# A change to a kernel

A Trainium2 kernel in raw Bass. Each change is traced through the code before it is run; then its result is given, and at the end why.

## The inputs

From the reference program:

~~~python
D_MODEL = 1024
BATCH = 1
SEQ = 256
DEPTH = 2
N_EVEN = (DEPTH + 1) // 2
N_ODD = DEPTH // 2
RMS_EPS = 1e-6
DA_HEADS = 4
DA_HEAD_DIM = 64
DA_V_DIM = 2 * DA_HEAD_DIM
DA_QK_WIDTH = 2 * DA_HEADS * DA_HEAD_DIM
DA_V_WIDTH = DA_HEADS * DA_V_DIM
Q_BLOCK = 128
ROPE_THETA = 500000.0
ROT_DIM = DA_HEAD_DIM // 4
SUBLN_EPS = 1e-5
SC_WIDTH = 512
SC_GROUPS = 8
SC_KERNEL = 3
EVEN_IN_WIDTH = 2 * DA_QK_WIDTH + DA_V_WIDTH + 3 * SC_WIDTH
EVEN_MIX_WIDTH = DA_V_WIDTH + SC_WIDTH
DN_HEADS = 8
DN_HEAD_DIM = 128
DN_WIDTH = DN_HEADS * DN_HEAD_DIM
DN_CONV = 4
DN_CHUNK = 64
ODD_IN_WIDTH = 4 * DN_WIDTH + 2 * DN_HEADS
D_FF = 3584
N_EXPERTS = 8
TOP_K = 2
EXPERT_D_FF = 3584
MOE_BLOCK = 256
PLE_DIM = 256
kernel_name = "hybrid_diffattn_shortconv_gdn_moe_trunk"
~~~

The reference program's inputs, by name, type and shape:

~~~text
x: float32 [1, 256, 1024]
p: float32 [2, 1, 256, 256]
positions: int32 [1, 256]
ln_mix: float32 [2, 1024]
ln_ffn: float32 [2, 1024]
ln_ple: float32 [2, 1024]
ln_final: float32 [1024]
w_in_even: float32 [1, 1024, 3072]
w_out_even: float32 [1, 1024, 1024]
lam_q1: float32 [1, 64]
lam_k1: float32 [1, 64]
lam_q2: float32 [1, 64]
lam_k2: float32 [1, 64]
subln_gain: float32 [1, 128]
conv_w_short: float32 [1, 3, 512]
w_in_odd: float32 [1, 1024, 4112]
conv_w_qkv: float32 [1, 4, 3072]
a_log: float32 [1, 8]
dt_bias: float32 [1, 8]
onorm_gain: float32 [1, 128]
w_out_odd: float32 [1, 1024, 1024]
w1_dense: float32 [1, 1024, 3584]
w3_dense: float32 [1, 1024, 3584]
w2_dense: float32 [1, 3584, 1024]
w_router: float32 [1, 1024, 8]
w1_moe: float32 [1, 8, 1024, 3584]
w3_moe: float32 [1, 8, 1024, 3584]
w2_moe: float32 [1, 8, 3584, 1024]
w_ple_gate: float32 [2, 1024, 1024]
w_ple_proj: float32 [2, 256, 1024]
~~~

## The kernel

This version passes the check below. Parts that the changes do not touch are left out, as marked.

~~~python
import math
from contextlib import ExitStack
import numpy as np
import concourse.bass as bass
from concourse import mybir
F32 = mybir.dt.float32
F32R = mybir.dt.float32r
I32 = mybir.dt.int32
ALU = mybir.AluOpType
ACT = mybir.ActivationFunctionType
AX = mybir.AxisListType.X
P = 128
SEQ = 256
D = 1024
NT = SEQ // P
KC = D // P
# ... lines 17 to 24 left out
LAM0 = 0.8 - 0.6 * math.exp(0.0)
SC_TAPS = 3
DN_TAPS = 4
HEADS_D = 8
QKV_CHUNKS = 3 * HEADS_D
# ... lines 30 to 34 left out
PIECE = 2048
RAW = 6
SPLIT = 3
# ... lines 38 to 48 left out
C_ID, C_UP, C_ONE, C_IOTA, C_LEV = 0, 128, 256, 384, 512
# ... lines 50 to 85 left out
    at = np.arange(HALF)
# ... lines 87 to 125 left out
def trunk(nc, a, out):
    ctx = ExitStack()
    with ctx:
# ... lines 129 to 132 left out
        raw = sb("raw", [P, RAW, PIECE])
        w_hi = sb("w_hi", [P, SPLIT, PIECE], F32R)
        w_lo = sb("w_lo", [P, SPLIT, PIECE], F32R)
        x_both = sb("x_both", [P, 2 * KC * SEQ], F32R)
        h = sb("h", [P, NT, D])
        hn = sb("hn", [P, NT, D])
        con = sb("con", [P, C_W])
        wba = sb("wba", [P, KC, 2 * HEADS_D])
        wrt = sb("wrt", [P, KC, NE])
        with ExitStack() as place:
            wba_s = place.enter_context(nc.sbuf_tensor("wba_s", [P, KC, 4 * HEADS_D], F32R))
        s4 = sb("s4", [P, SEQ])
        wrt_s = sb("wrt_s", [P, KC, 2 * NE], F32R)
# ... lines 146 to 149 left out
        gT = sb("gT", [P, 62])
        cwT = sb("cwT", [P, DN_TAPS * QKV_CHUNKS])
# ... lines 152 to 185 left out
        NBC = NE + MAX_OVER + 3
        ps = ctx.enter_context(nc.psum_tensor("ps", [P, 8, 512], F32))
        xs_both = x_both[:, :].rearrange("p (k u s) -> p k u s", k=KC, u=2)
        xs_hi, xs_lo = xs_both[:, :, 0, :], xs_both[:, :, 1, :]
        ident = con[:, C_ID:C_ID + P]
# ... lines 191 to 196 stand in the diff
            return ap.unsqueeze(1).broadcast_to([P, n, ap.shape[-1]])
        def along(ap, n):
            return ap.unsqueeze(2).broadcast_to([P, ap.shape[-1], n])
        def level_mask(l):
            return con[:, C_LEV + l * HALF:C_LEV + (l + 1) * HALF]
# ... lines 202 to 217 left out
        G_MIX, G_FFN, G_PLE, G_SUB, G_ON, G_CW = 0, 16, 32, 48, 49, 50
        GAIN_AT = [G_MIX, G_FFN, G_PLE, G_MIX + KC, G_FFN + KC, G_PLE + KC]
# ... lines 220 to 222 left out
        qkT = ar.take(KC, SEQ)
# ... lines 224 to 231 left out
        rows1 = ar.take(P)
        rows2 = ar.take(P)
# ... lines 234 to 243 left out
        with ExitStack() as place:
            rx_both = place.enter_context(nc.sbuf_tensor("rx_both", [P, 2 * KC * SEQ], F32R))
# ... lines 246 to 249 left out
        sgm, pp = hn, hn
# ... lines 251 to 255 left out
        xg_hi, xg_lo = xs_hi, xs_lo
# ... lines 257 to 259 left out
        rx = rx_both[:, :].rearrange("p (k u s) -> p k u s", k=KC, u=2)
# ... lines 261 to 305 left out
        GM = raw[:, RAW_ODD + 1, :].rearrange("p (t h s) -> p t h s", **by_tok)
        XT = GM
        LT, LO = (raw[:, RAW_ODD, u * NT * HEADS_D * HALF:(u + 1) * NT * HEADS_D * HALF].rearrange(
# ... lines 309 to 317 left out
        zs = hn
# ... lines 319 to 321 left out
        SIDE = [("l2", i) for i in range(2)] + [("lo", 0), ("lo", 1)]
# ... lines 323 to 326 left out
        hi_rdy, lo_rdy = sem("hi_rdy"), sem("lo_rdy")
# ... lines 328 to 336 left out
        n_std, n_hn, n_ps, n_hi, n_lo = (sem(x) for x in ("n_std", "n_hn", "n_ps", "n_hi", "n_lo"))
        eps_set, st_ps, st_sb = sem("eps_set"), sem("st_ps"), sem("st_sb")
# ... lines 339 to 370 left out
        m_hhi, m_hlo, m_y0, m_yhi, m_slot_ps, m_slot = (sem(x) for x in (
            "m_hhi", "m_hlo", "m_y0", "m_yhi", "m_slot_ps", "m_slot"))
        half_done, ss_first, ss_eps, rs_rdy, small_sb, pp_sb, gt_ps = (sem(x) for x in (
            "half_done", "ss_first", "ss_eps", "rs_rdy", "small_sb", "pp_sb", "gt_ps"))
        act_part, dve_part = sem("act_part"), sem("dve_part")
# ... lines 376 to 381 stand in the diff
        LAST_BANK = (7, 4)
        G_BANK = (0, 1, 6, 7)
        RC_BANK = (4, 5, 6, 3)
        CONV_BANK = (2, 6, 7, 6, 7, 6)
        def part_k(w, j, half):
# ... lines 387 to 391 left out
        def split_of(n, width):
            return tuple(w[:, n % SPLIT, :].rearrange("p (k n) -> p k n", n=width) for w in (w_hi, w_lo))
# ... lines 394 to 407 left out
        rows_ln = [
            (rows1[0:16, :], a["ln_mix"].rearrange("i (k p) -> (i k) p", p=P)),
            (rows1[16:32, :], a["ln_ffn"].rearrange("i (k p) -> (i k) p", p=P)),
            (rows1[32:48, :], a["ln_ple"].rearrange("i (k p) -> (i k) p", p=P)),
        ]
        rows_short = [
            (rows1[48:49, :], a["subln_gain"]),
            (rows1[49:50, :], a["onorm_gain"]),
            (rows1[50:62, :], a["conv_w_short"].rearrange("o j (m p) -> (o j m) p", p=P)),
            (rows2[0:96, :], a["conv_w_qkv"].rearrange("o j (m p) -> (o j m) p", p=P)),
# ... lines 418 to 421 left out
        def _(sp):
            def put(slot, src):
                dst = raw[:, slot, 0:src.shape[1] * src.shape[2]].rearrange("p (k n) -> p k n", n=src.shape[2])
                sp.dma_start(dst, src).then_inc(raw_in[slot], 16)
# ... lines 426 to 437 left out
            sp.dma_start(h[:, 0, :], x_v[:, 0, :]).then_inc(x_in[0], 16)
            sp.dma_start(h[:, 1, :], x_v[:, 1, :]).then_inc(x_in[1], 16)
            for dst, src in rows_short:
                sp.dma_start(dst, src).then_inc(rows_in, 16)
            sp.dma_start(raw[:, 0, 0:1024].rearrange("p (k n) -> p k n", n=512), static[0][:, 0:2, :]).then_inc(first_in, 16)
            sp.dma_start(raw[:, 0, 1024:PIECE].rearrange("p (k n) -> p k n", n=512), static[0][:, 2:4, :]).then_inc(raw_in[0], 16)
            for n, src in enumerate(static):
                if n == 0:
                    continue
                if n == 4:
                    for dst, at in small:
                        sp.dma_start(dst, at, allow_slow_non_contiguous=True).then_inc(small_in, 16)
                if n >= RAW:
                    sp.wait_ge(lo_rdy, raw_free(n))
                if n == P_PROJ_O:
                    sp.wait_ge(u_ps, 4)
# ... lines 454 to 464 left out
            for i in range(PER_PAIR):
                sp.wait_ge(lo_rdy, raw_free(P_MOE + i) if i < RAW else P_MOE + i - RAW + 1)
                if i == RAW_ODD:
                    sp.wait_ge(od_sb, 4)
                put(i % RAW, expert_piece(MOE_ORDER[i][1] // FJ, i))
            for b in range(1, PLAIN):
                for i in range(PER_PAIR):
                    sp.wait_ge(lo_rdy, b * PER_PAIR + (P_MOE + i - RAW + 1))
                    put(i % RAW, expert_piece(2 * b + MOE_ORDER[i][1] // FJ, i))
            sp.wait_ge(tab_rdy, 1)
            extras = sp.value_load(blk_i[0:1, 15:16], min_val=NE // 2 - PLAIN, max_val=(NE + MAX_OVER + 1) // 2 - PLAIN)
            npair = Turn(extras, PLAIN)
            with sp.Fori(0, extras) as extra:
                b = Turn(extra, PLAIN)
                e = [sp.value_load(blk_i[0:1, bass.ds(b * 2 + u, 1)], min_val=0, max_val=NE - 1) for u in range(2)]
                for i in range(PER_PAIR):
                    sp.wait_ge(lo_rdy, b * PER_PAIR + (P_MOE + i - RAW + 1))
                    put(i % RAW, expert_piece(e[MOE_ORDER[i][1] // FJ], i))
            for i, src in enumerate(gate_w[1]):
                sp.wait_ge(lo_rdy, npair * PER_PAIR + (P_MOE + i - RAW + 1))
                put(i % RAW, src)
            out_v = out.rearrange("o (t p) d -> p (o t) d", p=P)
# ... lines 487 to 493 stand in the diff
        def _(pe):
            def split_wait(n):
                pe.wait_ge(lo_rdy, n + 1)
            def product(acc, lhs, rhs, first, final):
# ... lines 498 to 501 left out
            def first(norm, k):
                if norm is not None:
                    pe.wait_ge(n_lo, KC * norm + k + 1)
# ... lines 505 to 518 left out
            def channels_out(bank, n, norm=None):
                wh, wl = split_of(n, SEQ)
                for c in range(2):
                    for k in range(KC):
                        if c == 0:
                            first(norm, k)
                        last = product(ps[:, bank, c * SEQ:(c + 1) * SEQ],
                                       (wh[:, k, c * P:(c + 1) * P], wl[:, k, c * P:(c + 1) * P]),
                                       (xs_hi[:, k, :], xs_lo[:, k, :]), k == 0, k == KC - 1)
                last.then_inc(piece_used, 1)
            def both_tokens_out(banks, n, norm=None):
                for half in range(2):
                    split_wait(n + half)
                    tokens_out(banks, (xs_hi, xs_lo), n + half, half, norm=norm)
            def turn(bank, src, done):
                for c in range(4):
                    last = pe.transpose(ps[:, bank, c * P:(c + 1) * P], src[:, c * P:(c + 1) * P], ident)
                last.then_inc(done, 1)
            def turn_h(n, half, tiles=(0, 1)):
                for t in tiles:
                    for k in range(4):
                        at = (k % 2) * SEQ + t * P
                        chunk = slice((4 * half + k) * P, (4 * half + k + 1) * P)
                        last = pe.transpose(ps[:, N_BANKS[n][2 * half + k // 2], at:at + P], h[:, t, chunk], ident)
                        if t == NT - 1 and k % 2:
                            last.then_inc(n_ps, 1)
            def norm_x(n, tiles=range(NT)):
# ... lines 546 to 575 stand in the diff
            pe.wait_ge(qkv_sb, 4)
            for b in range(4):
                for c in (2 * b, 2 * b + 1):
                    for t in range(NT):
                        at = (c % 2) * SEQ + t * P
                        last = pe.transpose(ps[:, 4 + b, at:at + P], qk[:, t, c * P:(c + 1) * P], ident)
# ... lines 582 to 601 left out
            def mix_out(j, half):
                n = P_OUT_E + 2 * (1 - half) + j
                split_wait(n)
                tokens_out((2 * j, 2 * j + 1), (xs_hi, xs_lo), n, half, opening=1, ready_k=conv_half if half else None)
# ... lines 606 to 613 left out
            for hd in range(HEADS_A):
# ... lines 615 to 617 left out
                for kt in range(NT):
                    for t in range(NT):
                        at = kt * SEQ + t * P
                        last = pe.transpose(ps[:, 4, at:at + P], adf[:, hd % 2, t, kt * P:(kt + 1) * P], ident)
# ... lines 622 to 639 left out
            for b in range(2):
                for hd in (2 * b, 2 * b + 1):
                    for t in range(NT):
                        at = (hd % 2) * SEQ + t * P
                        last = pe.transpose(ps[:, 4 + b, at:at + P], oat[:, t, hd, :], ident)
# ... lines 645 to 650 left out
            for t in range(NT):
                for k in range(4):
                    xk = tuple(v[:, k, t * P:(t + 1) * P] for v in (xs_hi, xs_lo))
# ... lines 654 to 659 left out
            def turn_p(i, bank):
                pe.wait_ge(p_in, 16 + 32 * i)
                for c in range(2):
                    for t in range(NT):
                        last = pe.transpose(ps[:, bank, c * SEQ + t * P:c * SEQ + (t + 1) * P],
                                            p_tok[:, t, c * P:(c + 1) * P], ident)
                last.then_inc(pT_ps, 1)
            def hidden(m, s, norm=None):
# ... lines 668 to 672 left out
                for c in range(2):
                    for k in range(KC):
                        if c == 0:
                            first(norm, k)
                        at = x_at(1, k)
                        pe.matmul(ps[:, 2 * m + c, :], wh[:, k, c * P:(c + 1) * P],
                                  x_both[:, at * 2 * SEQ:(at + 1) * 2 * SEQ], start=(k == 0), stop=False)
                    for k in range(KC):
                        last = pe.matmul(ps[:, 2 * m + c, 0:SEQ], wl[:, k, c * P:(c + 1) * P], xs_hi[:, x_at(1, k), :],
                                         start=False, stop=(k == KC - 1))
# ... lines 683 to 685 left out
            def hidden_part(c, ks):
                for k in ks:
                    first(1, k)
                    at = x_at(1, k)
                    pe.matmul(ps[:, c, :], wh[:, k, c * P:(c + 1) * P],
                              x_both[:, at * 2 * SEQ:(at + 1) * 2 * SEQ], start=(k == 0), stop=False)
                    last = pe.matmul(ps[:, c, 0:SEQ], wl[:, k, c * P:(c + 1) * P], xs_hi[:, at, :],
                                     start=False, stop=(k == KC - 1))
# ... lines 694 to 700 left out
            hidden_part(0, range(4, KC))
            hidden_part(1, range(4, KC)).then_inc(piece_used, 1)
            def root_rows(n, bank):
                for t in range(NT):
                    last = pe.matmul(ps[:, bank, t * P:(t + 1) * P], rstd[:, n, t:t + 1].broadcast_to([P, P]), ident,
# ... lines 706 to 710 left out
            for s in range(HALF_FJ):
# ... lines 712 to 720 left out
                for half in range(2):
                    for c in range(2):
                        for t in range(NT):
                            at = c * SEQ + t * P
                            cut = slice(half * 512, (half + 1) * 512)
                            last = product(ps[:, 4 + 2 * t + half, :],
                                           (g_hi[:, s % 2, at:at + P], g_lo[:, s % 2, at:at + P]),
                                           (wh[:, c, cut], wl[:, c, cut]),
# ... lines 729 to 732 left out
            def proj(n, c, j, t, bank):
                wh, wl = split_of(n, D)
                tok, cut = slice(t * P, (t + 1) * P), slice(j * 512, (j + 1) * 512)
                return product(ps[:, bank, :], (p_hi[:, c, tok], p_lo[:, c, tok]), (wh[:, c, cut], wl[:, c, cut]),
# ... lines 737 to 927 left out
            qkv_part(0, 1, range(KC)).then_inc(piece_used, 1)
# ... lines 929 to 933 left out
            qkv_part(1, 1, range(KC)).then_inc(piece_used, 1)
# ... lines 935 to 1091 left out
            pe.wait_ge(n_lo, KC * 4 + 4)
# ... lines 1093 to 1147 left out
            def scatter(done):
                for half in range(2):
                    pe.wait_ge(m_ysb, done + (half + 1))
                    cut = slice(half * 512, (half + 1) * 512)
                    for t in range(NT):
                        tok = slice(t * P, (t + 1) * P)
                        pe.matmul(ps[:, 2 + 4 * t + half, :], selT[:, tok], y_hi[:, cut], start=True, stop=False)
                        pe.matmul(ps[:, 2 + 4 * t + half, :], selT[:, tok], y_lo[:, cut],
                                  start=False, stop=True).then_inc(m_sc, 1)
            pe.wait_ge(m_hlo, 2 * NT)
            pe.wait_ge(n_lo, KC * 5)
# ... lines 1159 to 1162 left out
            def pair(b, opening, own, following):
                def ready(i):
                    pe.wait_ge(lo_rdy, b * PER_PAIR + (P_MOE + i + 1))
# ... lines 1166 to 1175 left out
                def slots_out(u):
                    for t in range(NT):
                        last = pe.transpose(ps[:, 6, t * P:(t + 1) * P], sel[:, t, u * P:(u + 1) * P].bitcast(F32),
                                            ident)
                    last.then_inc(m_sT_ps, 1)
                def down(s, parts=(0, 1)):
                    for part in parts:
# ... lines 1183 to 1185 left out
                        for half in range(2):
                            for c in range(2):
                                at = (2 * part + c) * P
                                cut = slice(half * 512, (half + 1) * 512)
                                last = product(ps[:, 4 + half, :],
                                               (g_hi[:, s % 2, at:at + P], g_lo[:, s % 2, at:at + P]),
                                               (wh[:, c, cut], wl[:, c, cut]), s % FJ == 0 and part == 0 and c == 0,
# ... lines 1193 to 1211 left out
                for s in range(STEPS):
# ... lines 1213 to 1220 left out
                    elif following:
# ... lines 1222 to 1241 left out
            for b in range(PLAIN):
                pair(b, b == 0, False, b < PLAIN - 1)
# ... lines 1244 to 1246 left out
            with pe.Fori(0, extras) as extra:
                b = Turn(extra, PLAIN)
                pair(b, False, True, False)
# ... lines 1250 to 1253 left out
            for j, half, t in ((0, 0, 0), (0, 0, 1), (0, 1, 0), (0, 1, 1), (1, 0, 0), (1, 1, 0)):
                i = 2 * j + half
                if t == 0:
                    pe.wait_ge(lo_rdy, npair * PER_PAIR + (P_MOE + i + 1))
                wh, wl = split_of(i, 512) if i < SPLIT else (
                    w.rearrange("p (k n) -> p k n", n=512) for w in (last_hi, last_lo))
                for k in range(4):
                    if t == 0 and j == 0:
                        pe.wait_ge(n_lo, KC * 5 + 4 * half + k + 1)
                    xk = tuple(v[:, 4 * half + k, t * P:(t + 1) * P] for v in (xs_hi, xs_lo))
# ... lines 1264 to 1267 left out
            for bank, cut in zip(LAST_BANK, (slice(0, SEQ), slice(SEQ, 512))):
                for half in range(2):
                    wh, wl = split_of(2, 512) if half == 0 else (
                        w.rearrange("p (k n) -> p k n", n=512) for w in (last_hi, last_lo))
                    for k in range(4):
                        xk = tuple(v[:, 4 * half + k, P:2 * P] for v in (xs_hi, xs_lo))
                        last = product(ps[:, bank, cut], xk, (wh[:, k, cut], wl[:, k, cut]),
# ... lines 1275 to 1277 left out
        def _(act):
            count = [0]
            def link(ins):
                count[0] += 1
                ins.then_inc(act_link, 1)
                act.wait_ge(act_link, count[0])
            def split(n, slot, used, landed):
# ... lines 1285 to 1287 left out
                act.activation(w_hi[:, n % SPLIT, :], raw[:, slot, :], ACT.Copy).then_inc(hi_rdy, 1)
# ... lines 1289 to 1296 left out
            def norm_std(n, h_wait):
                load_table(ACT.Sqrt)
                for t in range(NT):
                    h_wait(t)
                    link(act.activation(hn[:, t, :], h[:, t, :], ACT.Square, accum_out=ssq[:, n, t:t + 1]))
                    act.activation(std[:, n, t:t + 1], ssq[:, n, t:t + 1], ACT.Sqrt, scale=1.0 / D,
                                   bias=eps6[:, 0:1]).then_inc(n_std, 1)
            def h_is(n):
                return lambda t: act.wait_ge(h_ready, H_AT[n][t])
# ... lines 1306 to 1312 stand in the diff
                                     accum_out=ssh[:, n - 1, t, half:half + 1])
                if half == 0:
                    ins.then_inc(ss_first, 1)
                    act.wait_ge(ss_first, NT * (n - 1) + t + 1)
                else:
# ... lines 1318 to 1327 left out
            def part_hi(n, part):
                if n == 0 and part == 0:
                    act.wait_ge(first_in, 16)
                else:
                    act.wait_ge(raw_in[RAW_SLOT[n]], 16)
# ... lines 1333 to 1339 stand in the diff
            part_hi(1, 0)
# ... lines 1341 to 1346 stand in the diff
            act.activation(lame[:, :], lamd[:, :], ACT.Exp).then_inc(cs_lam, 1)
            for n in range(2):
                splits(P_QKV_E + 2 * n + 3)
                act.wait_ge(piece_used, P_QKV_E + 2 * n + 2)
                for t in range(NT):
                    act.activation(qk[:, t, n * 512:(n + 1) * 512], ps[:, 4 + 2 * n + t, :], ACT.Copy).then_inc(qkv_sb, 1)
            splits(P_QKV_E + 7)
            act.wait_ge(piece_used, P_QKV_E + 6)
            for t in range(NT):
                act.activation(vt[:, t, :], ps[:, t, :], ACT.Copy).then_inc(v_sb, 1)
            act.wait_ge(small_in, SMALL_IN)
            act.activation(wba_hi[:, :, :], wba[:, :, :], ACT.Copy).then_inc(small_hi, 1)
            act.activation(wrt_hi[:, :, :], wrt[:, :, :], ACT.Copy).then_inc(small_hi, 1)
            for b in range(2):
                act.wait_ge(qkT_ps, b + 1)
                act.activation(qkT[:, 2 * b:2 * b + 2, :], ps[:, 4 + b, :].rearrange("p (c s) -> p c s", c=2),
                               ACT.Copy).then_inc(qkT_sb, 1)
            splits(P_CONV_E + 2)
            def c_first(m):
                act.wait_ge(piece_used, P_CONV_E + m + 1)
                act.activation(cT[:, 2 * m:2 * m + 2, :], ps[:, CONV_BANK[m], :].rearrange("p (c s) -> p c s", c=2),
                               ACT.Copy).then_inc(c_sb, 1)
# ... lines 1369 to 1374 left out
            def probs_in(hd):
# ... lines 1376 to 1378 left out
                act.activation(aTt[:, hd % 2, :, :], ps[:, 4, :].rearrange("p (k s) -> p k s", k=NT),
                               ACT.Copy).then_inc(aT_sb, 1)
            def heads_in(hd):
                act.wait_ge(av_ps, hd + 1)
                act.activation(oat[:, :, hd, :], ps[:, 5, 0:SEQ].rearrange("p (t v) -> p t v", t=NT), ACT.Copy).then_inc(o_sb, 1)
# ... lines 1384 to 1389 left out
            def sc_first(m):
                act.wait_ge(mix_conv, 2 * m + 2)
                act.wait_ge(piece_used, P_CONV_E + 6)
                act.activation(xs_hi[:, 4 + 2 * m:6 + 2 * m, :], mix_c[:, 2 * m:2 * m + 2, :], ACT.Copy).then_inc(sc_hi, 1)
# ... lines 1394 to 1421 left out
            for b in range(2):
                act.wait_ge(oT_ps, b + 1)
                act.activation(xs_hi[:, 2 * b:2 * b + 2, :], ps[:, 4 + b, :].rearrange("p (c s) -> p c s", c=2),
                               ACT.Copy, scale=gT[:, G_SUB:G_SUB + 1]).then_inc(mix_hi, 1)
            splits(P_OUT_E + 4)
            def squared(n, t, half, at):
                act.wait_ge(h_ready, at)
                half_square(n, t, half, hn[:, t, half * 512:(half + 1) * 512])
            def root_row(i, bank):
                act.wait_ge(rb_ps, i + 1)
                act.activation(rb, ps[:, bank, 0:SEQ], ACT.Copy).then_inc(rb_sb, 1)
# ... lines 1433 to 1443 left out
            for s in range(HALF_FJ):
# ... lines 1445 to 1449 left out
                act.activation(g_hi[:, s % 2, :], gated[:, s % 2, :], ACT.Copy).then_inc(gated_hi, 1)
            def p_first(i, bank):
                act.wait_ge(pT_ps, i + 1)
                act.activation(p_hi, ps[:, bank, :].rearrange("p (c s) -> p c s", c=2), ACT.Copy).then_inc(pT_hi, 1)
# ... lines 1454 to 1492 left out
            def small_out(i, width, bank):
                act.wait_ge(small_ps, i + 1)
                act.activation(small_t[i][0:width, :], ps[0:width, bank, :], ACT.Copy).then_inc(small_sb, 1)
# ... lines 1496 to 1510 left out
            def l2_out(u):
# ... lines 1512 to 1514 left out
                act.activation(s4[:, :], ps[:, 2 + SIDE_AT["l2", u] % 2, 0:SEQ], ACT.Copy).then_inc(l2_sb, 1)
# ... lines 1516 to 1535 left out
            def x_first(t):
                act.wait_ge(x1_ps, t + 1)
                act.activation(Xc[:, t, :], ps[:, 4 + t, :], ACT.Copy).then_inc(x1_sb, 1)
            def middle(l, t):
                act.wait_ge(p_ps, at_level(l, t))
                rows = slice(0, P) if l < LEVELS else slice(HALF, P)
                act.activation(pm[rows, t, :], ps[rows, 4 + t, :], ACT.Copy).then_inc(p_sb, 1)
            def corner(t):
                act.wait_ge(corner_ps, t + 1)
                act.activation(XT[0:HALF, t, :, HALF:P], ps[0:HALF, 6 + t, :].rearrange("p (h s) -> p h s", s=HALF),
                               ACT.Copy, scale=-1.0).then_inc(corner_sb, 1)
# ... lines 1547 to 1602 left out
            for g in range(2):
                act.wait_ge(s_ps, g + 1)
                act.activation(S1[:, 4 * g:4 * g + 4, :], out_of(4 + g), ACT.Copy).then_inc(s_sb, 1)
            silu_z(0)
            for g in range(2):
                act.wait_ge(od_ps, g + 1)
                act.activation(AT[:, 0, 4 * g:4 * g + 4, :], out_of(6 + g), ACT.Copy).then_inc(od_sb, 1)
# ... lines 1610 to 1622 left out
            def heads_hi(g):
                for b in range(2 * g, 2 * g + 2):
                    act.wait_ge(odT_ps, b + 1)
                    act.activation(xs_hi[:, 2 * b:2 * b + 2, :], ps[:, 2 + b, :].rearrange("p (c s) -> p c s", c=2), ACT.Copy,
                                   scale=gT[:, G_ON:G_ON + 1]).then_inc(odT_hi, 1)
# ... lines 1628 to 1632 left out
            def tokens_split_hi(t, half):
                part = slice(half * 512, (half + 1) * 512)
                act.wait_ge(h_ready, H_AT[4][0] - 2 + 2 * half + t)
                act.activation(hn_hi[:, t, part], h[:, t, part], ACT.Copy).then_inc(m_hhi, 1)
# ... lines 1637 to 1654 left out
            def proj_out(j, t):
                act.activation(pp[:, t, j * 512:(j + 1) * 512], ps[:, 4 + 2 * j + t, :], ACT.Copy).then_inc(pp_sb, 1)
# ... lines 1657 to 1666 left out
            def tokens_hi(done, banks=G_BANK):
                for q, bank in enumerate(banks):
                    act.wait_ge(m_xg_ps, done + (q + 1))
                    for c in range(2):
                        k = 2 * q + c
                        last = act.activation(xg_hi[:, k, :], ps[:, bank, c * SEQ:(c + 1) * SEQ], ACT.Copy,
                                              scale=gT[:, GAIN_AT[4] + k:GAIN_AT[4] + k + 1])
                    last.then_inc(m_xhi, 1)
            tokens_hi(0, G_FIRST)
            def pair(b, opening, own, following):
# ... lines 1677 to 1690 left out
                def slots_in(u):
                    act.wait_ge(m_sT_ps, b * 2 + (u + 1))
                    act.activation(selT, ps[:, 6, 0:SEQ], ACT.Copy).then_inc(m_sT, 1)
                def y_first(u):
                    i = MOE_AT[2, u * FJ + FJ - 1, 1]
                    act.wait_ge(m_sT, b * 2 + (u + 1))
                    for half in range(2):
# ... lines 1698 to 1701 left out
                        act.activation(y_hi[:, half * 512:(half + 1) * 512], ps[:, 4 + half, :], ACT.Copy,
# ... lines 1703 to 1708 left out
                link_slot = act.activation(gslot, ps[:, 4 if opening else 3, 0:4].rearrange("p (u k) -> p u k", u=2),
                                           ACT.Copy)
# ... lines 1711 to 1720 left out
                for s in range(STEPS):
# ... lines 1722 to 1732 left out
                    act.activation(g_hi[:, s % 2, :], ps[:, 2 * (s % 2), :], ACT.Copy).then_inc(gated_hi, 1)
# ... lines 1734 to 1741 left out
            for b in range(PLAIN):
                pair(b, b == 0, False, b < PLAIN - 1)
# ... lines 1744 to 1746 left out
            with act.Fori(0, extras) as extra:
                b = Turn(extra, PLAIN)
                pair(b, False, True, False)
            def gate_piece(i):
# ... lines 1751 to 1753 left out
                act.activation(w_hi[:, i, :] if i < SPLIT else last_hi, raw[:, i % RAW, :], ACT.Copy).then_inc(hi_rdy, 1)
# ... lines 1755 to 1774 left out
            for q in range(2):
                cut = slice(q * SEQ, (q + 1) * SEQ)
                act.wait_ge(gt_ps, 5 + q)
                act.activation(sil[:, 1, cut], ps[:, LAST_BANK[q], cut], ACT.Sigmoid,
# ... lines 1779 to 1787 left out
            for t in range(NT):
                act.wait_ge(rs_rdy, 5 * NT + t + 1)
                act.activation(hn[:, t, 0:512], hn[:, t, 0:512], ACT.Copy, scale=rstd[:, 6, t:t + 1]).then_inc(act_part, 1)
        @block.gpsimd
        def _(pool):
            pool.wait_ge(neg_g, 2)
            pool.wait_ge(lo_rdy, raw_free(P_PROJ_O))
# ... lines 1795 to 1814 left out
        def _(dve):
            count = [0]
            def link(ins):
                count[0] += 1
                ins.then_inc(dve_link, 1)
                dve.wait_ge(dve_link, count[0])
            def split(n, slot, hi_count):
                dve.wait_ge(hi_rdy, hi_count)
                dve.tensor_tensor(w_lo[:, n % SPLIT, :], raw[:, slot, :],
                                  w_hi[:, n % SPLIT, :].bitcast(F32), ALU.subtract).then_inc(lo_rdy, 1)
# ... lines 1825 to 1830 left out
            dve.memset(eps5[:, :], SUBLN_EPS)
            dve.memset(upad[:, :, 0:SC_TAPS - 1], 0.0)
            dve.memset(eps6[:, :], RMS_EPS).then_inc(eps_set, 1)
            def norm_hn(n, tiles=range(NT)):
                for t in tiles:
# ... lines 1836 to 1845 stand in the diff
                dve.wait_ge(ss_first, NT * (n - 1) + t + 1)
                dve.tensor_scalar(epsh[:, n - 1, t:t + 1], ssh[:, n - 1, t, 0:1], 1.0 / D, RMS_EPS,
                                  ALU.mult, ALU.add).then_inc(ss_eps, 1)
            def half_rstd(n, t):
# ... lines 1850 to 1859 stand in the diff
                else:
                    dve.wait_ge(act_part, n + 1)
# ... lines 1862 to 1874 stand in the diff
            dve.tensor_copy(posc[:, :], posi[:, 0:NT])
            link(dve.tensor_copy(posrow, posi[:, NT:NT + SEQ]))
            for t in range(NT):
                dve.tensor_scalar(maskb[:, t, :], posrow, posc[:, t:t + 1], NEG, ALU.is_gt, ALU.mult)
                last = dve.tensor_scalar(ang[:, t, :], con[:, C_FREQ:C_FREQ + HALF_ROT], posc[:, t:t + 1], None, ALU.mult)
            link(last)
            link(dve.tensor_scalar(turns, ang, 1.0 / (2 * math.pi), 12582912.0, ALU.mult, ALU.add))
            link(dve.tensor_scalar(turns, turns, 12582912.0, None, ALU.subtract))
# ... lines 1883 to 1894 left out
            link(dve.scalar_tensor_tensor(nlam[:, :], lame[:, 1:2], LAM0, lame[:, 0:1], ALU.subtract, ALU.subtract))
            splits(P_QKV_E + 5)
            dve.wait_ge(cs_lam, 1)
            for t in range(NT):
# ... lines 1899 to 1906 left out
                dve.tensor_tensor(x1, rt[:, 0], rt[:, 1], ALU.subtract)
# ... lines 1908 to 1911 left out
            dve.tensor_tensor(wba_lo[:, :, :], wba[:, :, :], wba_hi[:, :, :].bitcast(F32), ALU.subtract).then_inc(small_lo, 1)
            dve.tensor_tensor(wrt_lo[:, :, :], wrt[:, :, :], wrt_hi[:, :, :].bitcast(F32), ALU.subtract).then_inc(small_lo, 1)
# ... lines 1914 to 1922 left out
            def taps(js):
                dve.wait_ge(xb_used, 2)
                for j in js:
                    for m in range(4):
                        tap = gT[:, G_CW + 4 * j + m:G_CW + 4 * j + m + 1]
# ... lines 1928 to 1938 left out
            def sc_second(m):
                dve.wait_ge(sc_hi, m + 1)
                dve.tensor_tensor(xs_lo[:, 4 + 2 * m:6 + 2 * m, :], mix_c[:, 2 * m:2 * m + 2, :],
                                  xs_hi[:, 4 + 2 * m:6 + 2 * m, :].bitcast(F32), ALU.subtract).then_inc(sc_lo, 1)
# ... lines 1943 to 1994 left out
            for b in range(2):
                dve.wait_ge(mix_hi, b + 1)
                dve.scalar_tensor_tensor(xs_lo[:, 2 * b:2 * b + 2, :], ps[:, 4 + b, :].rearrange("p (c s) -> p c s", c=2),
                                         gT[:, G_SUB:G_SUB + 1], xs_hi[:, 2 * b:2 * b + 2, :].bitcast(F32),
                                         ALU.mult, ALU.subtract).then_inc(mix_lo, 1)
# ... lines 2000 to 2008 left out
            norm_lo(1, range(0, 4))
# ... lines 2010 to 2013 left out
            norm_lo(1, range(4, 8))
# ... lines 2015 to 2018 left out
            for s in range(HALF_FJ):
# ... lines 2020 to 2036 left out
                dve.tensor_tensor(g_lo[:, s % 2, :], gated[:, s % 2, :], g_hi[:, s % 2, :].bitcast(F32),
                                  ALU.subtract).then_inc(gated_lo, 1)
            def p_second(i, bank):
                dve.wait_ge(pT_hi, i + 1)
                dve.tensor_tensor(p_lo, ps[:, bank, :].rearrange("p (c s) -> p c s", c=2), p_hi.bitcast(F32),
                                  ALU.subtract).then_inc(pT_lo, 1)
# ... lines 2043 to 2156 left out
            def xt_first(t):
                dve.wait_ge(bt_rdy, t + 1)
                dve.tensor_tensor(compact(XTc, t), over(diag, HEADS_D), compact(bt, t), ALU.subtract).then_inc(x1_rdy, 1)
            def update(l, t):
# ... lines 2161 to 2166 left out
                if l < LEVELS - 1:
                    dve.tensor_tensor(Xc[:, t, :], Xc[:, t, :], ps[:, 7, :], ALU.subtract)
                    dve.tensor_tensor(XTc[:, t, :], XTc[:, t, :], ps[:, 6, :], ALU.subtract).then_inc(x_sb, 1)
# ... lines 2170 to 2188 left out
            dve.tensor_tensor(dcy[:, :, 1, :], cum[:, :, 1, :], cum[:, :, 0, :], ALU.subtract).then_inc(cum_sb, 1)
# ... lines 2190 to 2288 left out
            for g in range(2):
                dve.wait_ge(od_ps, 2 + g + 1)
                dve.wait_ge(oi_sb, g + 1)
                dve.tensor_tensor(AT[:, 1, 4 * g:4 * g + 4, :], oint[:, 4 * g:4 * g + 4, :], out_of(6 + g),
                                  ALU.subtract).then_inc(od_sb, 1)
# ... lines 2294 to 2298 left out
            def heads_lo(g):
                for b in range(2 * g, 2 * g + 2):
                    dve.wait_ge(odT_hi, b + 1)
                    dve.scalar_tensor_tensor(xs_lo[:, 2 * b:2 * b + 2, :], ps[:, 2 + b, :].rearrange("p (c s) -> p c s", c=2),
                                             gT[:, G_ON:G_ON + 1], xs_hi[:, 2 * b:2 * b + 2, :].bitcast(F32),
                                             ALU.mult, ALU.subtract).then_inc(odT_lo, 1)
# ... lines 2305 to 2310 left out
            def tokens_split_lo(t, half):
                part = slice(half * 512, (half + 1) * 512)
                dve.wait_ge(m_hhi, 2 * half + t + 1)
                dve.tensor_tensor(hn_lo[:, t, part], h[:, t, part], hn_hi[:, t, part].bitcast(F32),
                                  ALU.subtract).then_inc(m_hlo, 1)
# ... lines 2316 to 2431 left out
            def pair(b, opening, own, following):
# ... lines 2433 to 2437 left out
                def y_second(u):
                    for half in range(2):
                        cut = slice(half * 512, (half + 1) * 512)
                        dve.wait_ge(m_yhi, b * 4 + (2 * u + half + 1))
                        dve.scalar_tensor_tensor(y_lo[:, cut], ps[:, 4 + half, :], gslot[:, u, 0:1],
                                                 y_hi[:, cut].bitcast(F32), ALU.mult, ALU.subtract).then_inc(m_ysb, 1)
# ... lines 2444 to 2448 left out
                for s in range(STEPS):
# ... lines 2450 to 2466 left out
                    dve.tensor_tensor(g_lo[:, s % 2, :], ps[:, 2 * (s % 2), :], g_hi[:, s % 2, :].bitcast(F32),
                                      ALU.subtract).then_inc(gated_lo, 1)
# ... lines 2469 to 2489 left out
            def gate_piece(i):
                dve.wait_ge(hi_rdy, npair * PER_PAIR + (P_MOE + i + 1))
                hi, lo = (w_hi[:, i, :], w_lo[:, i, :]) if i < SPLIT else (last_hi, last_lo)
                dve.tensor_tensor(lo, raw[:, i % RAW, :], hi.bitcast(F32), ALU.subtract).then_inc(lo_rdy, 1)
# ... lines 2494 to 2503 left out
            def out_scaled(t):
                half_rstd(6, t)
                dve.wait_ge(rs_rdy, 5 * NT + t + 1)
                dve.tensor_scalar(hn[:, t, 512:D], hn[:, t, 512:D], rstd[:, 6, t:t + 1], None,
                                  ALU.mult).then_inc(dve_part, 1)
# ... lines 2509 to 2517 left out
            for q in range(2):
                part, cut = slice(512 + q * SEQ, 512 + (q + 1) * SEQ), slice(q * SEQ, (q + 1) * SEQ)
                dve.wait_ge(sgm_sb, 2 * NT + 4 + q)
                link(dve.tensor_tensor(ptmp[:, 1, cut], sil[:, 1, cut], pp[:, 1, part], ALU.mult))
                dve.tensor_tensor(h[:, 1, part], h[:, 1, part], ptmp[:, 1, cut], ALU.add).then_inc(h_ready, 1)
# ... lines 2523 to 2551 left out
~~~

## The check

Each version is built for the chip and then run in the instruction-level simulator with its race detector on. The run must end, and the outputs must be finite and agree with the reference within bounds. A version can fail by a data race, a semaphore race, a deadlock, NaN or inf, wrong values, a read of memory that it has not written, or a refusal by the build. The simulator fills memory that was never written with NaN and refuses most reads of bytes that still belong to an earlier tile.

## Change 1, to the kernel above

~~~diff
--- before.py
+++ after.py
@@ -191,6 +191,9 @@
         upper = con[:, C_UP:C_UP + P]
         ones = con[:, C_ONE:C_ONE + P]
         iota = con[:, C_IOTA:C_IOTA + P]
+        def norm_ps(n, k):
+            bank = OPEN_BANK if (n, k) == (0, 1) else N_BANKS[n][k // 2]
+            return ps[:, bank, (k % 2) * SEQ:(k % 2 + 1) * SEQ]
         def x_at(n, k):
             return (k + KC // 2) % KC if n == 1 else k
         def over(ap, n):
@@ -376,6 +379,7 @@
         first_in = sem("first_in")
         H_AT = {1: (2, 3, 4), 2: (6, 7, 8), 3: (10, 11, 12), 4: (15, 16), 6: (19, 20)}
         H_MOE = (3, 4)
+        OPEN_BANK = 7
         N_BANKS = ((0, 1, 2, 3), (4, 5, 6, 7), (4, 6, 5, 7), (4, 5, 6, 7), (0, 1, 2, 3), (0, 1, 4, 5))
         G_FIRST, G_OWN = (0, 2, 1, 3), (0, 1, 4, 5)
         GATE_BANK = ((2, 3), (6, 7))
@@ -487,7 +491,7 @@
             for t in range(NT):
                 sp.wait_ge(act_part, 2 + t + 1)
                 sp.dma_start(out_v[:, t, 0:512], hn[:, t, 0:512]).then_inc(out_done, 16)
-                sp.wait_ge(dve_part, 2 + t + 1)
+                sp.wait_ge(dve_part, 3 + t + 1)
                 sp.dma_start(out_v[:, t, 512:D], hn[:, t, 512:D]).then_inc(out_done, 16)
             sp.wait_ge(out_done, 32 * NT)
         @block.tensor
@@ -546,30 +550,31 @@
                 for t in tiles:
                     pe.wait_ge(n_hn, NT * n + t + 1)
                     for k in range(KC):
-                        at = (k % 2) * SEQ + t * P
-                        last = pe.transpose(ps[:, N_BANKS[n][k // 2], at:at + P], hn[:, t, k * P:(k + 1) * P], ident)
+                        last = pe.transpose(norm_ps(n, k)[:, t * P:(t + 1) * P], hn[:, t, k * P:(k + 1) * P], ident)
                         if t == NT - 1 and k % 2:
                             last.then_inc(n_ps, 1)
             pe.wait_ge(eps_set, 1)
-            for i in range(18):
+            for i in range(16):
                 pe.matmul(ps[:, 7, 0:P], eps6[:, 0:1].broadcast_to([P, P]), eps6[:, 0:1].broadcast_to([P, P]), start=True, stop=True)
             pe.wait_ge(id_in, 16)
             norm_x(0, (0,))
             pe.wait_ge(rows_in, ROWS_IN)
-            pe.transpose(ps[:, 4, 0:62], rows1[0:62, :], ident[0:62, 0:62])
-            pe.transpose(ps[:, 4, 128:224], rows2[0:96, :], ident[0:96, 0:96]).then_inc(st_ps, 1)
+            pe.transpose(ps[:, 6, 0:62], rows1[0:62, :], ident[0:62, 0:62])
+            pe.transpose(ps[:, 6, 128:224], rows2[0:96, :], ident[0:96, 0:96]).then_inc(st_ps, 1)
             norm_x(0, (1,))
-            pe.wait_ge(st_sb, 2)
             for n in range(2):
                 wh, wl = split_of(n, 512)
                 for k in range(4):
-                    if k % 2 == 0:
-                        pe.wait_ge(lo_rdy if k else dve_part, n + 1)
+                    if n == 0 and k < 2:
+                        pe.wait_ge(dve_part, k + 1)
+                    elif k % 2 == 0:
+                        pe.wait_ge(lo_rdy if k else dve_part, n + 1 if k else n + 2)
                     first(0, 4 * n + k)
                     for t in range(NT):
                         xk = tuple(v[:, 4 * n + k, t * P:(t + 1) * P] for v in (xs_hi, xs_lo))
                         last = product(ps[:, 4 + t, :], xk, (wh[:, k, :], wl[:, k, :]), n == 0 and k == 0, n == 1 and k == 3)
                 last.then_inc(piece_used, 1)
+            pe.wait_ge(st_sb, 2)
             both_tokens_out((6, 7), P_QKV_E + 2)
             both_tokens_out((0, 1), P_QKV_E + 4)
             pe.wait_ge(rope_done, NT)
@@ -1306,7 +1311,7 @@
             def norm_hi(n, chunks=range(KC), x=xs_hi):
                 for k in chunks:
                     act.wait_ge(n_ps, 4 * n + k // 2 + 1)
-                    act.activation(x[:, x_at(n, k), :], ps[:, N_BANKS[n][k // 2], (k % 2) * SEQ:(k % 2 + 1) * SEQ], ACT.Copy,
+                    act.activation(x[:, x_at(n, k), :], norm_ps(n, k), ACT.Copy,
                                    scale=gT[:, GAIN_AT[n] + k:GAIN_AT[n] + k + 1]).then_inc(n_hi, 1)
             def half_square(n, t, half, junk):
                 ins = act.activation(junk, h[:, t, half * 512:(half + 1) * 512], ACT.Square,
@@ -1333,7 +1338,9 @@
                 cut = slice(part * 2 * 512, (part + 1) * 2 * 512)
                 act.activation(w_hi[:, n, cut], raw[:, RAW_SLOT[n], cut], ACT.Copy).then_inc(hi_rdy if part else act_part, 1)
             part_hi(0, 0)
-            act.wait_ge(st_sb, 2)
+            act.wait_ge(st_ps, 1)
+            act.activation(gT[:, :], ps[:, 6, 0:62], ACT.Copy).then_inc(st_sb, 1)
+            act.wait_ge(st_sb, 1)
             norm_hi(0, range(0, 2))
             part_hi(0, 1)
             norm_hi(0, range(2, 8))
@@ -1341,6 +1348,7 @@
             part_hi(1, 1)
             ahead[0] = 2
             splits(3)
+            act.wait_ge(st_sb, 3)
             act.wait_ge(ang_lam, 1)
             act.activation(cs[:, :, :, :], cs[:, :, :, :], ACT.Sin).then_inc(cs_lam, 1)
             act.wait_ge(ang_lam, 2)
@@ -1836,10 +1844,11 @@
                     dve.wait_ge(n_std, NT * n + t + 1)
                     link(dve.reciprocal(rstd[:, n, t:t + 1], std[:, n, t:t + 1]))
                     dve.tensor_scalar(hn[:, t, :], h[:, t, :], rstd[:, n, t:t + 1], None, ALU.mult).then_inc(n_hn, 1)
-            def norm_lo(n, chunks=range(KC), hi=xs_hi, lo=xs_lo):
+            def norm_lo(n, chunks=range(KC), hi=xs_hi, lo=xs_lo, pair=True):
                 for k in chunks:
-                    dve.wait_ge(n_hi, KC * n + 2 * (k // 2) + 2)
-                    dve.scalar_tensor_tensor(lo[:, x_at(n, k), :], ps[:, N_BANKS[n][k // 2], (k % 2) * SEQ:(k % 2 + 1) * SEQ],
+                    if pair:
+                        dve.wait_ge(n_hi, KC * n + 2 * (k // 2) + 2)
+                    dve.scalar_tensor_tensor(lo[:, x_at(n, k), :], norm_ps(n, k),
                                              gT[:, GAIN_AT[n] + k:GAIN_AT[n] + k + 1], hi[:, x_at(n, k), :].bitcast(F32),
                                              ALU.mult, ALU.subtract).then_inc(n_lo, 1)
             def half_eps(n, t):
@@ -1850,10 +1859,6 @@
                 dve.wait_ge(n_std, NT * n + t + 1)
                 dve.reciprocal(rstd[:, n, t:t + 1], std[:, n, t:t + 1]).then_inc(rs_rdy, 1)
             norm_hn(0)
-            dve.wait_ge(st_ps, 1)
-            link(dve.tensor_copy(gT[:, :], ps[:, 4, 0:62]))
-            dve.tensor_copy(cwT[:, :], ps[:, 4, 128:224]).then_inc(st_sb, 1)
-            dve.tensor_scalar(gT[:, G_SUB:G_SUB + 1], gT[:, G_SUB:G_SUB + 1], 1.0 - LAM0, None, ALU.mult).then_inc(st_sb, 1)
             def part_lo(n, part):
                 if part:
                     dve.wait_ge(hi_rdy, n + 1)
@@ -1862,13 +1867,21 @@
                 cut = slice(part * 2 * 512, (part + 1) * 2 * 512)
                 dve.tensor_tensor(w_lo[:, n, cut], raw[:, RAW_SLOT[n], cut], w_hi[:, n, cut].bitcast(F32),
                                   ALU.subtract).then_inc(lo_rdy if part else dve_part, 1)
-            dve.wait_ge(st_sb, 2)
-            part_lo(0, 0)
-            norm_lo(0, range(0, 2))
+            dve.wait_ge(act_part, 1)
+            for k in range(2):
+                cut = slice(k * 512, (k + 1) * 512)
+                dve.tensor_tensor(w_lo[:, 0, cut], raw[:, 0, cut], w_hi[:, 0, cut].bitcast(F32), ALU.subtract).then_inc(dve_part, 1)
+                dve.wait_ge(n_hi, k + 1)
+                norm_lo(0, range(k, k + 1), pair=False)
             part_lo(0, 1)
             norm_lo(0, range(2, 8))
             part_lo(1, 0)
             part_lo(1, 1)
+            dve.wait_ge(st_ps, 1)
+            dve.tensor_copy(cwT[:, :], ps[:, 6, 128:224]).then_inc(st_sb, 1)
+            dve.wait_ge(st_sb, 1)
+            dve.tensor_scalar(gT[:, G_SUB:G_SUB + 1], gT[:, G_SUB:G_SUB + 1], 1.0 - LAM0, None, ALU.mult).then_inc(st_sb, 1)
+            dve.wait_ge(st_sb, 3)
             ahead[0] = 2
             splits(3)
             dve.wait_ge(small_in, SMALL_IN)
~~~

### Trace

1. Hunks in order.
 - `norm_ps(n, k)`: PSUM view for a normalized chunk; only (0, 1) moves, to bank 7 columns 256:512.
 - `OPEN_BANK = 7`.
 - SP's last `dve_part` wait rises from `2 + t + 1` to `3 + t + 1`.
 - PE: `norm_x` uses `norm_ps`; 16 warming matmuls instead of 18; row transposes move from bank 4 to bank 6; the first loop gets new `dve_part` counts; `wait_ge(st_sb, 2)` moves below it.
 - ACT: `norm_hi` uses `norm_ps`; it copies `gT` out of bank 6 itself with `st_sb` +1, and waits `st_sb` 3 later.
 - DVE: `norm_lo` gains `pair`; the old `gT`/`cwT` block goes; the first half piece is split in two; `cwT` and the G_SUB scaling move after `part_lo(1, 1)`.

2. Names. `norm_ps` closes over `OPEN_BANK` and `N_BANKS`, both assigned in `trunk` before any engine body uses them. The keyword `pair` in `norm_lo` is a local that only hides the later `def pair`. It stands last, so existing positional calls keep their meaning.

3. Bank 7 as home of chunk 1. Warming matmuls write `ps[:, 7, 0:P]`; the chunk 1 transposes then write columns 256:384 (t=0) and 384:512 (t=1). Both come from PE, which completes its matmuls in program order by the Trainium skill's TensorE page. No other engine touches bank 7 before chunk 1 is ready. `n_ps` still rises at t=1 after k=1, 3, 5, 7, so ACT's k=0 and k=1 reads, at `n_ps` 1, follow chunks 0 and 1 of both tiles. The next occupant of bank 7 is `both_tokens_out((6, 7), ...)`, after the first loop, whose `first(0, 4 * n + k)` reaches `n_lo` 8, past the DVE read of chunk 1.

4. Bank conflicts in the opening: may DVE read a bank that ACT is still reading? The PSUM page makes even read against read an error within one bank and quadrant.
 - k=0: DVE waits `n_hi` 1, reads bank 0. ACT may be on k=1, in bank 7. PE has left bank 0, as `n_ps` 1 showed.
 - k=1: DVE waits `n_hi` 2, reads bank 7. ACT is past it, on `part_hi(0, 1)` or chunk 2 in bank 1.
 - k=2: the default `pair=True` waits `n_hi` 4, so ACT is done with chunks 2 and 3 of bank 1.
 - k=7: waits `n_hi` 8; ACT has left bank 3.
 PE is meanwhile writing banks 4 and 5 only. The separate bank for chunk 1 is exactly what permits the finer wait.

5. Row transposes in bank 6. PE writes columns 0:62 and 128:224, then `st_ps` 1. ACT waits `st_ps` 1 and copies 0:62 to `gT`, fp32 from PSUM to SBUF, legal on ScalarE. DVE copies 128:224 after `st_ps` 1; could ACT's copy overlap this? By then DVE has waited `n_hi` 8, and ACT issued its first `norm_hi` only behind `act.wait_ge(st_sb, 1)`, the completion of the copy. The reads are ordered. PE returns to bank 6 after `wait_ge(st_sb, 2)`.

6. What does `st_sb` 2 prove? Increments are ACT's copy (1), `cwT` (2), G_SUB (3). ACT's comes first by the chain of step 5; the two DVE ones follow on a strict FIFO queue. Value 2 therefore covers both readers of bank 6. ACT's wait for 1 cannot be met by a DVE increment, because DVE reaches those only after `n_hi`, which ACT raises after that wait. DVE's own `wait_ge(st_sb, 1)` is already true by ACT's increment, whether or not `cwT` has landed. No ambiguous increment remains.

7. Readers of `gT`. The removed waits were PE's, ACT's and DVE's `st_sb` 2. ACT's scale operand now follows its own `st_sb` 1. DVE's scalar read in `norm_lo` follows `n_hi`, which follows that same wait. G_SUB's in-place scaling touches column 48, while `norm_hi(0)` reads columns 0 to 7, so those bytes are disjoint; it also starts after ACT's whole-tile write. Later ACT use of column 48 stands behind `act.wait_ge(st_sb, 3)`, and DVE's own later reads of `cwT` and column 48 behind `dve.wait_ge(st_sb, 3)`. PE reads neither buffer.

8. `dve_part` counts. Old increments were 1 and 2, then 3 and 4 in `out_scaled`; new ones are 1 (n=0, k=0), 2 (n=0, k=1), 3 (`part_lo(1, 0)`), then 4 and 5 in `out_scaled`. PE: k=0 waits 1, k=1 waits 2, k=2 waits `lo_rdy` 1. For n=1, k=0 gives `n + 2` = 3 and k=2 gives `lo_rdy` 2. SP waits 4 and 5. All agree in the printed lines. Any other `dve_part` wait would be in left-out lines.

9. The split pieces. Part 0 was columns 0:1024; the two cuts are 0:512 and 512:1024, matching `wl[:, 0, :]` and `wl[:, 1, :]` at width 512. SP loads piece 0 into `raw[:, 0, ...]`. `dve.wait_ge(act_part, 1)` covers `w_hi` of the whole part, and ACT had waited `first_in` 16, so `raw` is ordered through it.

10. Is there a cycle? DVE finishes both `norm_hn(0)` tiles before any new wait, so PE gets `n_hn` 1 and 2. PE issues the row transposes, then tile 1; ACT needs `st_ps` then `n_ps`; DVE needs `n_hi`. PE's first loop needs `n_lo`, `dve_part`, `lo_rdy` from DVE work preceding the `cwT` block. PE then waits `st_sb` 2, which DVE reaches without any PE product. ACT's `st_sb` 3 comes after `part_hi(1, 1)`, which is the last thing DVE needed from ACT. The interior of `splits(3)` is left out; its first pending piece, n=2, has a fresh `w_hi` slot. The order closes.

11. Accumulation. The first loop starts banks 4 and 5 at `n == 0 and k == 0`. The row transposes no longer sit in bank 4, so dropping the early `st_sb` wait exposes no reader there. Warming matmuls produce a value nobody reads, so their count matters only for time.

12. Weighing. Counts, bank homes and the moved readers all close. The riskiest access is DVE's read of chunk 0 while ACT reads chunk 1; `OPEN_BANK if (n, k) == (0, 1)` keeps these in banks 0 and 7. Second is PE's reuse of bank 6, closed by `pe.wait_ge(st_sb, 2)`. The remaining doubt is a user of `dve_part` or `st_sb` in unseen lines. The forecast is that the version passes.

Verdict before the run: it passes the check (chance of passing: 90 in 100).

### Result

The version passed the check.

## Why change 1 passed

A near version failed with a data race:

~~~text
PsumBankConflict: PSUM bank conflict (core 0): DVE READ(ps) and the earlier Activation READ(ps) both use PSUM bank 0, partitions 0-31, and nothing orders them: the earlier instruction is Activation instruction #13 and engine DVE is only synchronized with Activation instructions through #12.
Prior Instruction I-11126 : ACT Activation wait:S[n_ps]>=1 out=[dt.float32r@x_both_set+512:[[4096, 128], [1, 256]]] in=[dt.float32@ps_set+256:[[4096, 128], [1, 256]], 0, dt.float32@gT_set+1:[[62, 128], [1, 1]], 0] func=ActivationFunctionType.Copy  update:S[n_hi]++1
[cut]
~~~

From that version to this one:

~~~diff
--- before.py
+++ after.py
@@ -192,4 +192,7 @@
         ones = con[:, C_ONE:C_ONE + P]
         iota = con[:, C_IOTA:C_IOTA + P]
+        def norm_ps(n, k):
+            bank = OPEN_BANK if (n, k) == (0, 1) else N_BANKS[n][k // 2]
+            return ps[:, bank, (k % 2) * SEQ:(k % 2 + 1) * SEQ]
         def x_at(n, k):
             return (k + KC // 2) % KC if n == 1 else k
@@ -377,4 +380,5 @@
         H_AT = {1: (2, 3, 4), 2: (6, 7, 8), 3: (10, 11, 12), 4: (15, 16), 6: (19, 20)}
         H_MOE = (3, 4)
+        OPEN_BANK = 7
         N_BANKS = ((0, 1, 2, 3), (4, 5, 6, 7), (4, 6, 5, 7), (4, 5, 6, 7), (0, 1, 2, 3), (0, 1, 4, 5))
         G_FIRST, G_OWN = (0, 2, 1, 3), (0, 1, 4, 5)
@@ -547,6 +551,5 @@
                     pe.wait_ge(n_hn, NT * n + t + 1)
                     for k in range(KC):
-                        at = (k % 2) * SEQ + t * P
-                        last = pe.transpose(ps[:, N_BANKS[n][k // 2], at:at + P], hn[:, t, k * P:(k + 1) * P], ident)
+                        last = pe.transpose(norm_ps(n, k)[:, t * P:(t + 1) * P], hn[:, t, k * P:(k + 1) * P], ident)
                         if t == NT - 1 and k % 2:
                             last.then_inc(n_ps, 1)
@@ -1309,5 +1312,5 @@
                 for k in chunks:
                     act.wait_ge(n_ps, 4 * n + k // 2 + 1)
-                    act.activation(x[:, x_at(n, k), :], ps[:, N_BANKS[n][k // 2], (k % 2) * SEQ:(k % 2 + 1) * SEQ], ACT.Copy,
+                    act.activation(x[:, x_at(n, k), :], norm_ps(n, k), ACT.Copy,
                                    scale=gT[:, GAIN_AT[n] + k:GAIN_AT[n] + k + 1]).then_inc(n_hi, 1)
             def half_square(n, t, half, junk):
@@ -1846,5 +1849,5 @@
                     if pair:
                         dve.wait_ge(n_hi, KC * n + 2 * (k // 2) + 2)
-                    dve.scalar_tensor_tensor(lo[:, x_at(n, k), :], ps[:, N_BANKS[n][k // 2], (k % 2) * SEQ:(k % 2 + 1) * SEQ],
+                    dve.scalar_tensor_tensor(lo[:, x_at(n, k), :], norm_ps(n, k),
                                              gT[:, GAIN_AT[n] + k:GAIN_AT[n] + k + 1], hi[:, x_at(n, k), :].bitcast(F32),
                                              ALU.mult, ALU.subtract).then_inc(n_lo, 1)
~~~

The tightest place is DVE's new wait `dve.wait_ge(n_hi, k + 1)`. At k=0 it passes once ACT has read chunk 0, while ACT may already be reading chunk 1. The rule, from the Trainium skill's PSUM page and applied by the message, is that two engines may not use one bank and quadrant at once, reads against reads included.

In the near version both chunks lay in bank 0. The message shows ACT instruction #13 reading `ps_set+256`, with `gT_set+1` as scale and `x_both_set+512` as output: chunk 1. DVE was synchronized only through #12, which is consistent with chunk 0's copy and `n_hi` 1. DVE's read is therefore likely the chunk 0 operand of `norm_lo`; the message does not print that instruction.

Here `OPEN_BANK if (n, k) == (0, 1)` with `OPEN_BANK = 7` puts chunk 1 in bank 7. PE's transposes, ACT's copy and DVE's subtraction all take their address from `norm_ps`, so all three moved together. At k=1 DVE waits for `n_hi` 2; ACT has then left bank 7. From k=2 on, `pair=True` waits for both chunks of a bank, the wait that protected bank 0 in the passing kernel. Bank 7's next use, `both_tokens_out((6, 7), P_QKV_E + 2)`, follows a loop that needs `n_lo` up to 8.

On a chip. No chip run of this version is shown, and a pass in the simulator leaves that open.

The trace in hindsight. The forecast was right. Step 4 decided it, and step 12 named the same access, chunk 0 against chunk 1, and the line that separates them.

Step 4 has a false statement: "PE is meanwhile writing banks 4 and 5 only". `n_ps` reaches 1 after chunk 1 of tile 1, and PE may then still be transposing chunks 2 to 7 into banks 1, 2 and 3. ACT and DVE are in banks 0 and 7 at k=0 and k=1, and later chunks wait on `n_ps`, so the conclusion stands. Its k=1 line is also too narrow: ACT waits only on `n_ps` there, not on DVE, so it may be past chunk 2, in banks 1 to 3, and still not in bank 7.

Step 7's "PE reads neither buffer" rests on left-out lines. Steps 8 and 10 noted theirs, other `dve_part` users and the inside of `splits`; the pass settles both doubts in the simulator.

To carry over. When a wait that covered a pair of PSUM chunks is loosened to one chunk at a time, check that the chunk the other engine may still be reading lies in a different bank, since two reads of one bank and quadrant also conflict.
